# A change to a kernel

A Trainium2 kernel in Tile. Each change is traced through the code before it is run; then its result is given, and at the end why.

## The inputs

From the reference program:

~~~python
D_MODEL = 1024
BATCH = 1
SEQ = 1024
DEPTH = 2
DEC_BATCH = 1
DEC_SEQ = 256
PAST_LEN = 128
GRID_W = 64
HEAD_DIM = 64
N_Q_HEADS = 8
N_KV_HEADS = 2
Q_PER_KV = N_Q_HEADS // N_KV_HEADS
Q_WIDTH = N_Q_HEADS * HEAD_DIM
KV_WIDTH = N_KV_HEADS * HEAD_DIM
SG_GROUPS = 8
SG_GROUP_DIM = 64
SG_WIDTH = SG_GROUPS * SG_GROUP_DIM
CHUNK = 128
Q_BLOCK = 128
D_FF = 2048
CONV_W = 3
ROPE_THETA = 10000.0
EPS = 1e-6
IN_WIDTH = Q_WIDTH + 2 * KV_WIDTH + 2 * SG_WIDTH + 2 * D_MODEL
kernel_name = "hybrid_gqa_gmlp_convffn_encoder"
_drawn_inputs = setup_inputs
def setup_inputs(seed: int = 0) -> dict:
    key = jax.random.key(seed)
    ks = jax.random.split(key, 20)
    f32 = jnp.float32
    def nrm(k, shape, fan_in):
        return jax.random.normal(k, shape, f32) * (fan_in ** -0.5)
    def gain(k, shape):
        return 1.0 + 0.02 * jax.random.normal(k, shape, f32)
    return {
        "x_prompt": jax.random.normal(ks[0], (BATCH, SEQ, D_MODEL), f32),
        "x_sample": jax.random.normal(ks[1], (DEC_BATCH, DEC_SEQ, D_MODEL), f32),
        "attn_norm_g": gain(ks[2], (DEPTH, D_MODEL)),
        "w_in": nrm(ks[3], (DEPTH, D_MODEL, IN_WIDTH), D_MODEL),
        "q_norm_g": gain(ks[4], (DEPTH, HEAD_DIM)),
        "k_norm_g": gain(ks[5], (DEPTH, HEAD_DIM)),
        "sg_norm_g": gain(ks[6], (DEPTH, SG_WIDTH)),
        "sg_w": nrm(ks[7], (DEPTH, SG_GROUPS, CHUNK, CHUNK), CHUNK),
        "sg_b": gain(ks[8], (DEPTH, SG_GROUPS, CHUNK)),
        "w_branch_a": nrm(ks[9], (DEPTH, Q_WIDTH, D_MODEL), Q_WIDTH),
        "w_branch_b": nrm(ks[10], (DEPTH, SG_WIDTH, D_MODEL), SG_WIDTH),
        "w_mix_out": nrm(ks[11], (DEPTH, D_MODEL, D_MODEL), D_MODEL),
        "ffn_norm_g": gain(ks[12], (DEPTH, D_MODEL)),
        "w_up": nrm(ks[13], (DEPTH, D_MODEL, 2 * D_FF), D_MODEL),
        "conv_w": nrm(ks[14], (DEPTH, CONV_W, 2 * D_FF), CONV_W),
        "conv_b": 0.02 * jax.random.normal(ks[15], (DEPTH, 2 * D_FF), f32),
        "w_down": nrm(ks[16], (DEPTH, D_FF, D_MODEL), D_FF),
        "final_norm_g": gain(ks[17], (D_MODEL,)),
    }
def setup_inputs(seed=0):
    import zlib
    import numpy as np
    out = dict(_drawn_inputs(seed))
    spreads = {}
    factors = {'attn_norm_g': 2.934,
     'q_norm_g': 8.0,
     'k_norm_g': 8.0,
     'sg_norm_g': 5.447,
     'sg_b': 5.84,
     'ffn_norm_g': 2.788,
     'conv_b': 2.707,
     'final_norm_g': 2.871}
    for name, (base, spread) in spreads.items():
        noise = np.random.default_rng([zlib.crc32(name.encode()), seed]).standard_normal(out[name].shape)
        drawn = base * np.exp(spread * noise) if base else spread * noise
        out[name] = __import__('jax').numpy.asarray(drawn.astype(out[name].dtype))
    for name, factor in factors.items():
        out[name] = (out[name] * factor).astype(out[name].dtype)
    return out
~~~

## The kernel

This version passes the check below. Parts that the changes do not touch are left out, as marked.

~~~python
import math
from contextlib import ExitStack
import numpy as np
import concourse.bass as bass
import concourse.tile as tile
from concourse import mybir
from concourse._compat import with_exitstack
from concourse.masks import make_identity
F32 = mybir.dt.float32
F32R = mybir.dt.float32r
AF = mybir.ActivationFunctionType
ALU = mybir.AluOpType
AX = mybir.AxisListType
P = 128
D = 1024
S_P, S_S = 1024, 256
NT = S_P + S_S
DEPTH = 2
TILE_ORDER = "mmmmmmAmm2A1t"
LAST_ORDER = "mmmmmmmAm21tAAu3AAv"
DFF = 2048
HD = 64
NH = 8
GRID_W = 64
EPS = 1e-6
GO = (0, 512, 1024)
GN = (512, 512, 256)
GORDER = (2, 0, 1)
NTILE = NT // P
TILES_PER_LAYER = 94
MIX_TILES = 46
SPLITS_PER_LAYER = MIX_TILES + 22 * 4 + 4
CQ, CK, CV, CU, CVS, CGA, CGB = 0, 512, 640, 768, 1280, 1792, 2816
C_ATT, C_FFN, C_FIN, C_SG, C_CW, C_CB = 0, 16, 32, 40, 48, 48 + 192
NCV = 48 + 192 + 64
class FM:
    def __init__(self, alloc, nk, dt, name):
        self.nk, self.dt, self.name, self.alloc = nk, dt, name, alloc
        self.slots = [None, None, None]
    def per(self, g):
        return min(self.nk, 2 if g < 2 else 4)
    def make(self, g):
        if self.slots[g] is None:
            per = self.per(g)
            self.slots[g] = [
                self.alloc([P, per, GN[g]], self.dt, f"{self.name}_{g}_{i}")
                for i in range(self.nk // per)
            ]
        return self
    def slot(self, g, i):
        return self.slots[g][i]
    def ch(self, g, k):
        per = self.per(g)
        return self.slots[g][k // per][:, k % per, :]
    def tok(self, t, k):
        g = min(t // 4, 2)
        o = t * P - GO[g]
        return self.ch(g, k)[:, o : o + P]
class FMR:
    def __init__(self, hi, lo, per=2):
        self.h, self.l, self.per, self.n = hi, lo, per, per * len(hi)
    def hi(self, k):
        return self.h[k // self.per][:, k % self.per]
    def lo(self, k):
        return self.l[k // self.per][:, k % self.per]
class SOp:
    def __init__(self, alloc, np, name):
        self.alloc, self.np, self.name = alloc, np, name
        self.a, self.b, self.c, self.d = ([None] * np for _ in range(4))
        self.s = None
    def pair(self, x, i):
        t = getattr(self, x)
        t[i] = [self.alloc([P, 2, 512], F32R, f"{self.name}{x}{j}{i}") for j in "hl"]
        return t[i]
    def b22(self, i):
        self.d[i] = self.alloc([P, 2, 512], F32R, f"{self.name}d{i}")
        return self.d[i]
    def sample(self):
        n = self.np // 2
        self.s = [[self.alloc([P, 4, 256], F32R, f"{self.name}s{j}{i}") for i in range(n)] for j in "hl"]
        return self.s
    def get(self, what, i):
        if what == "B22":
            return self.d[i][:, 0], self.d[i][:, 1]
        t, j = {"B11": ("a", 0), "B21": ("a", 1), "T1": ("b", 0), "T4": ("b", 1), "T3": ("c", 0), "T2": ("c", 1)}[what]
        h, l = getattr(self, t)[i]
        return h[:, j], l[:, j]
    def smp(self, k):
        return self.s[0][k // 4][:, k % 4], self.s[1][k // 4][:, k % 4]
LEFT = {"A11": (0, 0), "A21": (0, 1), "A12": (1, 0), "A22": (1, 1), "S2": (2, 0), "S3": (2, 1), "S4": (3, 0), "S1": (3, 1)}
@with_exitstack
def encoder_trunk(ctx, tc, xT, wts, sgw, sgb, cvec, qkg, rope, yT):
    nc = tc.nc
    ctx.enter_context(tc.manual_schedule())
    cpool = ctx.enter_context(tc.tile_pool(name="cpool", bufs=1))
    spool = ctx.enter_context(tc.tile_pool(name="spool", bufs=48))
    tpool = ctx.enter_context(tc.tile_pool(name="tpool", bufs=5))
    smpool = ctx.enter_context(tc.tile_pool(name="smpool", bufs=4))
    dpool = ctx.enter_context(tc.tile_pool(name="dpool", bufs=1, space=bass.MemoryType.DRAM))
    psum = []
    def psum_layout(doubles):
        while psum:
            psum.pop().release()
        if doubles is None:
            return
        for n, bufs in (("p2", doubles), ("p1", 8 - 2 * doubles)):
            if bufs:
                psum.append(
                    tc.alloc_tile_pool(name=n, bufs=bufs, space=bass.MemoryType.PSUM, reuse_waits="tile")
                )
    psum_layout(2)
    def salloc(shape, dt, name):
        return spool.tile(shape, dt, name=name, tag="s")
    def talloc(shape, dt, name):
        return tpool.tile(shape, dt, name=name, tag="t")
    def two():
        return psum[0].tile([P, S_P], F32, name="two", tag="two")
    def one():
        return psum[-1].tile([P, 512], F32, name="one", tag="one")
    ident = cpool.tile([P, P], F32, name="ident")
    make_identity(nc, ident)
    ones_r = cpool.tile([P, P], F32R, name="ones_r")
    ones = ones_r.bitcast(F32)
    nc.vector.memset(ones, 1.0)
    warm = cpool.tile([P, 1], F32, name="warm")
    nc.scalar.activation(out=warm, in_=ones[:, 0:1], func=AF.Identity)
    nhalf = cpool.tile([P, 16], F32, name="nhalf")
    nc.vector.memset(nhalf, -0.5)
    cv = cpool.tile([P, NCV], F32, name="cv")
# ... lines 130 to 138 left out
    class Weights:
        def __init__(self):
            self.nst = 0
            self.nsp = 0
            self.st = {}
            self.hl = {}
            self.summed = None
            self.ahead = 3
        def fetch(self, upto):
            while self.nst < min(upto, DEPTH * TILES_PER_LAYER):
                for _ in self.fetch_parts(1):
                    pass
        def fetch_parts(self, parts):
            i = self.nst
            t = spool.tile([P, 1024], F32, name=f"st{i}", tag="s")
            self.st[i] = t
            self.nst += 1
            n = 1024 // parts
            for j in range(parts):
                c = slice(j * n, (j + 1) * n)
                nc.sync.dma_start(out=t[:, c], in_=wts[i][:, c])
                yield
        def presum(self, eng=None):
            kind, r = plan[self.nsp]
            if kind != "c" or self.summed == r:
                return
            self.summed = r
            eng = eng or nc.gpsimd
            ta, tb = self.st[r], self.st[r + 1]
            a11, a21, a12, a22 = ta[:, :512], ta[:, 512:], tb[:, :512], tb[:, 512:]
            eng.tensor_tensor(out=a22, in0=a21, in1=a22, op=ALU.add)
            eng.tensor_tensor(out=a21, in0=a11, in1=a21, op=ALU.subtract)
            eng.tensor_tensor(out=a11, in0=a22, in1=a11, op=ALU.subtract)
            eng.tensor_tensor(out=a12, in0=a12, in1=a11, op=ALU.subtract)
        def split(self, engs, parts=1):
# ... lines 174 to 182 left out
            hi = spool.tile([P, 1024], F32R, name=f"wh{i}", tag="s")
            lo = spool.tile([P, 1024], F32R, name=f"wl{i}", tag="s")
# ... lines 185 to 187 left out
            for j in range(parts):
# ... lines 189 to 195 left out
                yield
        def ensure(self, upto, engs=None):
            while self.nsp < min(upto, len(plan)):
                for _ in self.split(engs or (nc.gpsimd,)):
                    pass
        def __getitem__(self, i):
            return self.hl[i]
    W = Weights()
    both = (nc.vector, nc.gpsimd)
    def wk(i, j, n):
        hi, lo = W[i]
        return hi[:, j * n : (j + 1) * n], lo[:, j * n : (j + 1) * n]
    def mm3(out, whi, wlo, mhi, mlo, start, stop, more=False):
        nc.tensor.matmul(out=out, lhsT=whi, rhs=mhi, start=start, stop=False, skip_group_check=more)
        nc.tensor.matmul(out=out, lhsT=whi, rhs=mlo, start=False, stop=False, skip_group_check=more)
        nc.tensor.matmul(out=out, lhsT=wlo, rhs=mhi, start=False, stop=stop, skip_group_check=more)
    def split_hi(out, in_):
        nc.scalar.copy(out=out, in_=in_)
    def split_lo(out, in_, hi, eng):
        eng.tensor_tensor(out=out, in0=in_, in1=hi.bitcast(F32), op=ALU.subtract)
    def rsqrt_small(dst, src, n):
        nc.gpsimd.tensor_tensor(out=dst, in0=src, in1=nhalf[:, :n], op=ALU.pow)
    deferred = []
    def pop_deferred():
        if deferred:
            deferred.pop(0)()
    def flush_deferred():
        while deferred:
            deferred.pop(0)()
    rstd_t = cpool.tile([P, 16], F32, name="rstd_t")
    class Norm:
        def __init__(self, x, gcol, hhi, hlo):
            self.x, self.gcol, self.hhi, self.hlo = x, gcol, hhi, hlo
            self.acc, self.diag = {}, {}
            self.rb = None
        def parts(self, g, k):
            self.hhi.make(g)
            self.hlo.make(g)
            xs, hi = self.x.ch(g, k), self.hhi.ch(g, k)
            gk = cv[:, self.gcol + k : self.gcol + k + 1]
            nc.scalar.activation(out=hi, in_=xs, func=AF.Identity, scale=gk)
            nc.vector.scalar_tensor_tensor(
                out=self.hlo.ch(g, k), in0=xs, scalar=gk, in1=hi.bitcast(F32),
                op0=ALU.mult, op1=ALU.subtract,
            )
        def squares(self, g, i, eng=None, later=False):
            n = GN[g]
            eng = eng or nc.gpsimd
            sq = talloc([P, 2, n], F32, f"sq{i}")
            if g < 2:
                src = self.x.slot(g, i)
            else:
                src = self.x.slot(2, i // 2)[:, 2 * (i % 2) : 2 * (i % 2) + 2, :]
            nc.scalar.activation(out=sq, in_=src, func=AF.Square)
            if i == 0:
                self.acc[g] = sq
            def add():
                acc = self.acc[g]
                if i > 0:
                    eng.tensor_tensor(out=acc, in0=acc, in1=sq, op=ALU.add)
                if i == 3:
                    eng.tensor_tensor(out=acc[:, 0], in0=acc[:, 0], in1=acc[:, 1], op=ALU.add)
            if later:
                return add
            add()
        def pair(self, g, i):
            if self.hhi is not None:
                self.parts(g, 2 * i)
                self.parts(g, 2 * i + 1)
            self.squares(g, i)
        def stat(self, g):
            n = GN[g]
            nt = n // P
            acc = self.acc.pop(g)
            ps = one()[:, :n]
            nc.tensor.matmul(out=ps, lhsT=ones, rhs=acc[:, 0], start=True, stop=True)
            own = acc[:, 1].rearrange("p (t n) -> p t n", n=P)
            nc.vector.tensor_tensor(
                out=own, in0=ps.rearrange("p (t n) -> p t n", n=P),
                in1=ident.unsqueeze(1).to_broadcast([P, nt, P]), op=ALU.mult,
            )
            v = smpool.tile([P, 4], F32, name="nv", tag="nv")[:, :nt]
            nc.vector.tensor_reduce(out=v, in_=own, axis=AX.X, op=ALU.add)
            nc.vector.tensor_scalar(
                out=v, in0=v, scalar1=1.0 / D, scalar2=EPS, op0=ALU.mult, op1=ALU.add
            )
            rsqrt_small(rstd_t[:, 4 * g : 4 * g + nt], v, nt)
        def spread(self, g):
            nt = GN[g] // P
            r = rstd_t[:, 4 * g : 4 * g + nt]
            r2 = smpool.tile([P, 2, 4], F32R, name="r2", tag="r2")
            nc.vector.tensor_copy(out=r2[:, 0, :nt], in_=r)
            nc.vector.tensor_tensor(
                out=r2[:, 1, :nt], in0=r, in1=r2[:, 0, :nt].bitcast(F32), op=ALU.subtract
            )
            self.diag[g] = d = talloc([P, 2, nt, P], F32R, "diag")
            for j in range(2):
                nc.vector.tensor_tensor(
                    out=d[:, j], in0=ident.unsqueeze(1).to_broadcast([P, nt, P]),
                    in1=r2[:, j, :nt].bitcast(F32).unsqueeze(2).to_broadcast([P, nt, P]), op=ALU.mult,
                )
        def bcast(self, g):
            n = GN[g]
            ps = one()[:, :n]
            d = self.diag.pop(g)
            for j in range(2):
                nc.tensor.matmul(
                    out=ps, lhsT=ones_r, rhs=d[:, j].rearrange("p a b -> p (a b)"),
                    start=(j == 0), stop=(j == 1),
                )
            if self.rb is None:
                self.rb = talloc([P, NT], F32, "rstd_b")
            nc.scalar.copy(out=self.rb[:, GO[g] : GO[g] + n], in_=ps)
# ... lines 309 to 326 left out
    def feature_group(ps, g, wb, ahi, alo, nk):
        out = ps[0][:, GO[g] : GO[g] + GN[g]] if g < 2 else ps[1][:, : GN[2]]
        for k in range(nk):
            whi, wlo = wb(k)
            mm3(out, whi, wlo, ahi.ch(g, k), alo.ch(g, k), k == 0, k == nk - 1)
    def feature_chunk(wb, ahi, alo, nk, order=GORDER):
        ps = (two(), one())
        for g in order:
            feature_group(ps, g, wb, ahi, alo, nk)
        return ps
    def times(out, ps, in1):
        return [
            lambda: nc.vector.tensor_tensor(out=out[:, :S_P], in0=ps[0], in1=in1[:, :S_P], op=ALU.mult),
            lambda: nc.vector.tensor_tensor(
                out=out[:, S_P:], in0=ps[1][:, :S_S], in1=in1[:, S_P:], op=ALU.mult
            ),
        ]
    def run(fs):
        for f in fs:
            f()
    def token_rows(ps, t, wi, per, n):
        for k in range(8):
            token_k(ps, t, k, wi, per, n)
            yield k
    def token_k(ps, t, k, wi, per, n):
        whi, wlo = wk(wi + k // per, k % per, n)
        nc.tensor.matmul(out=ps, lhsT=hhi.tok(t, k), rhs=whi, start=(k == 0), stop=False)
        nc.tensor.matmul(out=ps, lhsT=hhi.tok(t, k), rhs=wlo, start=False, stop=False)
        nc.tensor.matmul(out=ps, lhsT=hlo.tok(t, k), rhs=whi, start=False, stop=(k == 7))
    def move_x(src, dst, xx, g, load, only=None):
        per = xx.per(g)
        for i in range(8 // per) if only is None else (only,):
            d = (src if load else dst)[i * per * P : (i + 1) * per * P, GO[g] : GO[g] + GN[g]].rearrange(
                "(c p) n -> p c n", p=P
            )
            if load:
                nc.sync.dma_start(out=xx.slot(g, i), in_=d)
            else:
                nc.sync.dma_start(out=d, in_=xx.slot(g, i))
    x = FM(salloc, 8, F32, "x0")
    hhi, hlo = FM(salloc, 8, F32R, "hh0"), FM(salloc, 8, F32R, "hl0")
    norm = Norm(x, C_ATT, hhi, hlo)
# ... lines 369 to 393 left out
    for l in range(DEPTH):
# ... lines 395 to 397 left out
        else:
            xs_dram = dpool.tile([D, NT], F32, name="xspill")
# ... lines 400 to 402 left out
        sgw_t = spool.tile([P, 1024], F32, name="sgw_t", tag="s")
        nc.sync.dma_start(out=sgw_t, in_=sgw[l])
        sgb_t = spool.tile([P, 4, P], F32, name="sgb_t", tag="s")
# ... lines 406 to 409 left out
        def vs_mm(t, last=False):
            vps[t] = one()
            for k in token_rows(vps[t], t, wb0, 2, 512):
                if last and k % 2 == 1:
                    W.ensure(wb0 + 4 + k // 2 + 1, both)
        def vs_post(t):
# ... lines 416 to 420 left out
            ss = smpool.tile([P, 1], F32, name="vss", tag="vss")
            nc.scalar.activation(out=sq, in_=dst, func=AF.Square, accum_out=ss)
            v = smpool.tile([P, 1], F32, name="vv", tag="vv")
# ... lines 424 to 426 left out
            r = smpool.tile([P, 1], F32, name="vr", tag="vr")
# ... lines 428 to 530 left out
        for c in range(8):
# ... lines 532 to 543 left out
            d = dpool.tile([P, NT], F32, name=f"tbd{l}_{c}")
# ... lines 545 to 548 left out
        for i in range(2):
            r = spool.tile([P, 2, 8, HD], F32, name=f"rope{i}", tag="s")
# ... lines 551 to 561 left out
        for c in range(8):
# ... lines 563 to 567 left out
            d = dpool.tile([P, NT], F32, name=f"gad{l}_{c}")
            nc.sync.dma_start(out=d, in_=sg)
            ga_d.append(d)
        def rope1(src, nh, i, t, tmp):
# ... lines 572 to 575 left out
            ss = smpool.tile([P, 8], F32, name="qss", tag="qss")
            r = smpool.tile([P, 8], F32, name="qr", tag="qr")
# ... lines 578 to 602 left out
        def rope2(ts, r, nh):
            t1, sq = ts
            nc.gpsimd.tensor_tensor(out=t1, in0=t1, in1=sq, op=ALU.add)
            t3 = t1.rearrange("p (h d) -> p h d", d=HD)
            nc.gpsimd.tensor_tensor(
                out=t3, in0=t3, in1=r.unsqueeze(2).to_broadcast([P, nh, HD]), op=ALU.mult
            )
            return t3
# ... lines 611 to 616 left out
        def first_queries(a, b):
            a.ps, b.ps = one(), one()
            for h in range(2):
                for job in (a, b):
                    for k in range(4 * h, 4 * h + 4):
                        token_k(job.ps, job.t, k, qi, 2, 512)
                    if h == 1 or job is b:
                        yield
        class QTile:
            def __init__(self, t):
                self.t = t
            def mm(self):
                self.ps = one()
                for _ in token_rows(self.ps, self.t, qi, 2, 512):
                    yield
            def s1(self):
                tmp = talloc([P, 1280], F32, "rt")
                self.t3, self.r = rope1(self.ps, NH, 0, self.t, tmp)
            def s2(self):
                self.t3 = rope2(self.t3, self.r, NH)
# ... lines 637 to 655 left out
            def __init__(self, t):
                self.t = t
            def mm(self):
                self.ps = one()
                for _ in token_rows(self.ps[:, :256], self.t, kvi, 4, 256):
                    pass
# ... lines 662 to 681 left out
            def s2(self):
                self.t3 = rope2(self.t3, self.r, 2)
# ... lines 684 to 700 left out
        class Unit:
            def __init__(self, t, hp):
                self.t, self.hp, self.kv = t, hp, hp // 2
                self.nk = 1024 if t < 8 else 256
                self.p, self.m, self.s = [None, None], [None, None], [None, None]
                self.ps = [None, None]
                self.pT = None
            def scores(self, a):
# ... lines 709 to 717 left out
                m = smpool.tile([P, 1], F32, name="mx", tag="mx")
# ... lines 719 to 722 left out
            def expo(self, a):
# ... lines 724 to 729 left out
                s = smpool.tile([P, 1], F32, name="sm", tag="sm")
# ... lines 731 to 735 left out
            def scale(self, a):
                r = smpool.tile([P, 1], F32, name="rs", tag="rs")
                nc.vector.reciprocal(out=r, in_=self.s[a])
                p = self.p[a][:, : self.nk]
                nc.gpsimd.tensor_scalar(
                    out=p, in0=p, scalar1=r, scalar2=1.0, op0=ALU.mult, op1=ALU.mult
                )
            def transposes(self, a):
                nb = self.nk // P
                if self.pT is None and self.t >= 8:
                    pt = talloc([P, 2, 2, 256], F32R, "pTs")
                    self.pT = [[pt[:, 0], pt[:, 1]]]
                elif self.pT is None:
                    self.pT = []
                    for b in range(0, nb, 4):
# ... lines 751 to 754 left out
                for b in range(0, nb, 4):
# ... lines 756 to 761 left out
                    hi = self.pT[b // 4][0][:, :, a * P : (a + 1) * P]
                    lo = self.pT[b // 4][1][:, :, a * P : (a + 1) * P]
                    nc.scalar.copy(out=hi, in_=ps[:, :n])
                    nc.vector.tensor_tensor(
                        out=lo, in0=ps[:, :n], in1=hi.bitcast(F32), op=ALU.subtract
                    )
            def pv(self, part):
                nb = self.nk // P
                if part == 0:
                    self.po = one()[:, :256]
                for b in range(nb * part // 2, nb * (part + 1) // 2):
                    kt = b if self.t < 8 else 8 + b
                    lhsT = vG[kt // 4][:, kt % 4, self.kv]
                    for j in range(2):
                        nc.tensor.matmul(
                            out=self.po, lhsT=lhsT, rhs=self.pT[b // 4][j][:, b % 4],
                            start=(b == 0 and j == 0), stop=(b == nb - 1 and j == 1),
                        )
            def out1(self):
                ps = self.po
                self.ot = ot = smpool.tile([P, 2, P], F32, name="ot", tag="ot", bufs=2)
                nc.scalar.copy(out=ot[0:64, 0], in_=ps[64:128, 0:128])
                nc.scalar.copy(out=ot[64:128, 0], in_=ps[0:64, 128:256])
            def out2(self):
                ps, ot = self.po, self.ot
                for a in range(2):
                    rows = slice(64 * a, 64 * a + 64)
                    nc.vector.tensor_tensor(
                        out=ot[rows, 1], in0=ps[rows, a * P : (a + 1) * P], in1=ot[rows, 0], op=ALU.add
                    )
            def out3(self):
                ot = self.ot
                g = min(self.t // 4, 2)
                ohi.make(g)
                olo.make(g)
                hi = ohi.tok(self.t, self.hp)
                nc.scalar.copy(out=hi, in_=ot[:, 1])
                nc.gpsimd.tensor_tensor(
                    out=olo.tok(self.t, self.hp), in0=ot[:, 1], in1=hi.bitcast(F32), op=ALU.subtract
                )
# ... lines 802 to 804 left out
        def stage(f, n):
            if n < nh:
                u, a = heads[n]
                f(u, a)
        def attention_step(n):
# ... lines 810 to 818 left out
            if n % 2 == 1:
                stage(Unit.scale, n + 1)
            if n >= 6 and n % 2 == 0:
                heads[n - 6][0].out3()
            if n >= 3:
                heads[n - 3][0].pv(1 - n % 2)
            if n >= 5 and n % 2 == 1:
                heads[n - 5][0].out2()
            if n >= 4 and n % 2 == 0:
                heads[n - 4][0].out1()
            stage(Unit.transposes, n)
            stage(Unit.expo, n + 2)
        W.ensure(qi + 2)
        jobs = [KVTile(t) for t in torder] + [QTile(t) for t in torder]
        n = NTILE
        for i, job in enumerate(jobs[:n]):
# ... lines 835 to 839 left out
            job.s1()
        W.ensure(qi + 4, both)
        mm = first_queries(jobs[n], jobs[n + 1])
        next(mm)
# ... lines 844 to 853 left out
        def do(c, i):
            nonlocal step
            if c == "m":
                if i not in mms:
                    mms[i] = jobs[i].mm()
                next(mms[i])
            elif c in "tu":
                jobs[i - 2].tr()
            elif c == "v":
                jobs[i - 1].tr()
            elif c in "23":
                jobs[i - 1].s2()
            elif c == "1":
                jobs[i].s1()
            elif i >= n + 3:
                attention_step(step)
                step += 1
# ... lines 871 to 878 left out
        for n in range(step, nh):
            attention_step(n)
            if 24 <= n < 40:
                if n % 4 == 0:
                    prep = W.split((nc.gpsimd,), 4)
                next(prep)
        units[-3].out3()
# ... lines 886 to 890 left out
        def last_pv():
            u = units[-1]
            u.pv(0)
            u.pv(1)
            u.out1()
            u.out2()
            u.out3()
        x = FM(salloc, 8, F32, f"xm{l}")
        gates = {}
        def load_gates(c):
            a = talloc([P, NT], F32, "ga_s")
            b = talloc([P, NT], F32, "tb_s")
            nc.sync.dma_start(out=a, in_=ga_d[c])
            nc.sync.dma_start(out=b, in_=tb_d[c])
            gates[c] = (a, b)
        def operand(n, name):
            out = []
            for g in range(2):
                out.append(FMR([salloc([P, 2, 512], F32R, f"{name}h{g}") for _ in range(n // 2)],
                               [salloc([P, 2, 512], F32R, f"{name}l{g}") for _ in range(n // 2)]))
            s2 = [salloc([P, 2, 2, 256], F32R, f"{name}2") for _ in range(n // 2)]
            out.append(FMR([a[:, 0] for a in s2], [a[:, 1] for a in s2]))
            return out
        def put(op, k, buf):
            for g in range(3):
                src = buf[:, GO[g] : GO[g] + GN[g]]
                split_hi(op[g].hi(k), src)
                split_lo(op[g].lo(k), src, op[g].hi(k), nc.gpsimd)
        def merge(c, tile_i, op, k, later, mid=None):
            ps = (two(), one())
            for g in (2, 0, 1):
                if g == 1 and mid is not None:
                    mid()
                feature_group(ps, g, lambda k: wk(tile_i, (c % 2) * 4 + k, P), ohi, olo, 4)
            a, b = gates.pop(c)
            def fin():
                put(op, k, a)
                if c + 2 < 8:
                    load_gates(c + 2)
            fs = times(a, ps, a) + [
                lambda: nc.gpsimd.tensor_tensor(out=a, in0=a, in1=b, op=ALU.add),
                fin,
            ]
            if later:
                deferred.extend(fs)
            else:
                run(fs)
        def accumulate(op, g, oc, wblock, xx):
            ps = one()[:, : GN[g]]
            n = op[g].n
            for k in range(n):
                whi, wlo = wblock(oc, k)
                mm3(ps, whi, wlo, op[g].hi(k), op[g].lo(k), k == 0, k == n - 1)
            dst = xx.ch(g, oc)
            nc.vector.tensor_tensor(out=dst, in0=dst, in1=ps, op=ALU.add)
            pop_deferred()
        def round_mid(op, tile_i, xx):
            wblock = lambda oc, k: wk(tile_i + oc // 4, (oc % 4) * 2 + k, P)
            for oc in range(8):
                for g in range(3):
                    accumulate(op, g, oc, wblock, xx)
                if oc % 4 == 3:
                    W.ensure(tile_i + oc // 4 + 4)
            flush_deferred()
        def round_last(op, tile_i, xx, nm, final=False, hook=None, order=None):
            n = op[0].n
            per = 8 // n
            wblock = lambda oc, k: wk(tile_i + oc // per, (oc % per) * n + k, P)
            W.ensure(tile_i + n)
            order = order or ((0, 1, 2) if final else GORDER)
            eng = nc.vector if final else nc.gpsimd
            add = None
            for gi, g in enumerate(order):
                p = order[gi - 1] if gi else None
                for oc in range(8):
                    accumulate(op, g, oc, wblock, xx)
                    if add is not None:
                        add()
                        add = None
                    if hook is not None:
                        hook(gi, g, oc)
                        if gi == 2 and oc % per == per - 1:
                            W.ensure(tile_i + 4 + oc // per + 1, (nc.vector,))
                        continue
                    if final and gi and oc == 2:
                        nm.stat(p)
                        nm.spread(p)
                    if final and gi and oc == 3 + gi:
                        nm.bcast(p)
                        deferred.extend(nm.finish(p, yT))
                    if not final and gi == 1 and oc == 4:
                        nm.stat(p)
                    if oc % 2 == 1:
                        if nm.hhi is not None:
                            nm.parts(g, oc - 1)
                            nm.parts(g, oc)
                        if final:
                            add = nm.squares(g, oc // 2, eng, True)
                        elif gi > 0:
                            nm.squares(g, oc // 2, eng)
                    if not final and gi == 0 and oc == 7:
                        for i in range(4):
                            nm.squares(g, i, eng)
                    if not final and gi == 2 and oc == 1:
                        nm.spread(order[0])
                    if gi == 2 and oc % per == per - 1:
                        W.ensure(tile_i + 4 + oc // per + 1, (nc.vector,))
            if final:
                add()
                pop_deferred()
                nm.stat(2)
                flush_deferred()
                nm.spread(2)
                nm.bcast(2)
                run(nm.finish(2, yT))
            flush_deferred()
        load_gates(0)
        for g in range(3):
            x.make(g)
            move_x(xs_dram, None, x, g, True)
        wi = wb0 + 34
        m0 = operand(2, "m0")
        merge(0, wi, m0, 0, False, mid=last_pv)
        load_gates(1)
        units = heads = None
        merge(1, wi, m0, 1, False)
        W.ensure(wi + 4)
        m1 = operand(2, "m1")
        merge(2, wi + 1, m1, 0, False)
        merge(3, wi + 1, m1, 1, True)
        W.ensure(wi + 5)
        round_mid(m0, wi + 2, x)
        m0 = None
        m2 = operand(4, "m2")
        for c in range(4, 8):
            merge(c, wi + 4 + (c - 4) // 2, m2, c - 4, c == 7)
            if c % 2 == 1:
                W.ensure(wi + 8 + (c - 4) // 2)
        round_mid(m1, wi + 6, x)
        kG = vG = qT = m1 = None
        norm = Norm(x, C_FFN + 8 * l, None, None)
        hop = SOp(salloc, 4, "h")
        xs2 = dpool.tile([D, NT], F32, name="xmid")
        def hnorm(g, k):
            xk = x.ch(g, k)
            nc.vector.scalar_tensor_tensor(
                out=xk, in0=xk, scalar=cv[:, norm.gcol + k : norm.gcol + k + 1],
                in1=norm.rb[:, GO[g] : GO[g] + GN[g]], op0=ALU.mult, op1=ALU.mult,
            )
        def split2(t, src, eng):
            split_hi(t[0], src)
            split_lo(t[1], src, t[0], eng)
        def h_sample(i):
            for k in range(4 * i, 4 * i + 4):
                hnorm(2, k)
            if i == 0:
                hop.sample()
            split2((hop.s[0][i], hop.s[1][i]), x.slot(2, i), nc.gpsimd)
        def h_pair(g, i):
            for k in (2 * i, 2 * i + 1):
                hnorm(g, k)
        def split_both(t, src):
            split_hi(t[0], src)
            return [
                lambda j=j, e=e: split_lo(t[1][:, j], src[:, j], t[0][:, j], e)
                for j, e in ((0, nc.vector), (1, nc.gpsimd))
            ]
        def b22(o, i, op, eng):
            d = op.b22(i)
            split_hi(d[:, 0], o[:, 1])
            split_lo(d[:, 1], o[:, 1], d[:, 0], eng)
        def sums_first(e, o, eng):
            eng.tensor_tensor(out=e[:, 0], in0=o[:, 0], in1=e[:, 0], op=ALU.subtract)
            eng.tensor_tensor(out=o[:, 0], in0=o[:, 1], in1=o[:, 0], op=ALU.subtract)
            eng.tensor_tensor(out=o[:, 1], in0=o[:, 1], in1=e[:, 0], op=ALU.subtract)
        def sum_t4(e, o, eng):
            eng.tensor_tensor(out=e[:, 1], in0=e[:, 1], in1=o[:, 1], op=ALU.subtract)
        def h_hook(gi, g, oc):
            i = oc // 2
            if oc % 2 == 1 and not (g == 2 and oc % 4 == 1):
                move_x(None, xs2, x, g, False, only=i if g < 2 else oc // 4)
            if oc % 2 == 1:
                norm.squares(g, i, nc.vector if gi == 2 else nc.gpsimd)
            if gi == 1:
                if oc == 3:
                    norm.stat(1)
                elif oc == 4:
                    norm.spread(1)
                elif oc == 6:
                    norm.bcast(1)
                elif oc == 7:
                    h_pair(1, 0)
            elif gi == 2:
                if oc == 0:
                    h_pair(1, 1)
                elif oc == 1:
                    norm.stat(2)
                    h_pair(1, 2)
                elif oc == 2:
                    norm.spread(2)
                    h_pair(1, 3)
                elif oc == 3:
                    norm.bcast(2)
                    h_sample(0)
                elif oc == 4:
                    h_sample(1)
                elif oc < 7:
                    for q in (2 * oc - 10, 2 * oc - 9):
                        b22(x.slot(1, q), q, hop, nc.gpsimd)
        W.ahead = 4
        round_last(m2, wi + 8, x, norm, hook=h_hook, order=(1, 2, 0))
        wi += 12
        m2 = ohi = olo = None
        class Product:
            def __init__(self, v, b0, op):
                self.v, self.b0, self.op = v, b0, op
                self.x = self.y = self.z = self.s = None
            def w(self, what, i):
                t, half = LEFT[what]
                hi, lo = W[self.v[t]]
                o = half * 512 + (self.b0 + i) * P
                return hi[:, o : o + P], lo[:, o : o + P]
            def mm(self, out, left, right, more=False):
                for i in range(self.op.np):
                    whi, wlo = self.w(left, i)
                    bhi, blo = self.op.get(right, i)
                    mm3(out, whi, wlo, bhi, blo, not more and i == 0, i == self.op.np - 1, more)
            def first(self):
                self.x, self.y = one(), one()
                for i in range(self.op.np):
                    for out, left, right in ((self.x, "A11", "B11"), (self.y, "A12", "B21")):
                        mm3(out, *self.w(left, i), *self.op.get(right, i), i == 0, i == self.op.np - 1)
            def direct_steps(self):
                self.s = one()
                n = 2 * self.op.np
                for m, ws in enumerate((("A11", "A12"), ("A21", "A22"))):
                    out = self.s[:, 256 * m : 256 * m + 256]
                    for k in range(n):
                        mm3(out, *self.w(ws[k % 2], k // 2), *self.op.smp(k), k == 0, k == n - 1)
                        if k % (n // 2) == n // 2 - 1:
                            yield
            def direct(self):
                for _ in self.direct_steps():
                    pass
            def p6(self):
                self.mm(self.x, "S2", "T2", True)
            def p5(self):
                self.z = one()
                self.mm(self.z, "S1", "T1")
            def p7(self):
                self.mm(self.x, "S3", "T3", True)
            def p4(self):
                self.mm(self.y, "A22", "T4")
            def p3(self):
                self.mm(self.z, "S4", "B22", True)
        final = l == DEPTH - 1
        actd = dpool.tile([DFF, NT], F32, name="actd")
        class Up:
            def __init__(self, j, v):
                self.j, self.p = j, Product(v, 0, hop)
                self.raw = [None, None]
                self.raw_s = None
                self.dst = [None, None]
                self.tap = [None, None]
            def alloc_raw(self, m):
                if self.raw[m] is None:
                    if self.j == 0:
                        t = talloc([P, NT], F32, "raw")
                        self.raw[m] = t[:, :S_P]
                    else:
                        self.raw[m] = salloc([P, S_P], F32, "raw")
                return self.raw[m]
            def part(self, m, half):
                return self.alloc_raw(m)[:, 512 * half : 512 * half + 512]
            def snap(self, m, half):
                nc.scalar.copy(out=self.part(m, half), in_=self.p.x)
            def add(self, m, half, ps, src=None):
                o = self.part(m, half)
                nc.vector.tensor_tensor(out=o, in0=o if src is None else src, in1=ps, op=ALU.add)
            def sample(self):
                if self.raw_s is None:
                    self.raw_s = salloc([P, 2, S_S], F32, "raw_s")
                nc.scalar.copy(out=self.raw_s, in_=self.p.s.rearrange("p (m n) -> p m n", n=S_S))
            def c22(self):
                self.snap(1, 0)
                self.add(1, 1, self.p.z, self.part(1, 0))
            def c21(self):
                self.add(1, 0, self.p.y)
            def c12(self):
                self.add(0, 1, self.p.z)
            def conv(self, m):
                c = self.j + 16 * m
                c0 = C_CW + l * 96 + c
                w0, w1, w2 = (cv[:, c0 + 32 * i : c0 + 32 * i + 1] for i in range(3))
                bias = cv[:, C_CB + l * 32 + c : C_CB + l * 32 + c + 1]
                d = self.dst[m] = talloc([P, NT], F32, "conv")
                r, rs = self.raw[m], self.raw_s[:, m]
                nc.scalar.activation(out=d[:, :S_P], in_=r, func=AF.Identity, scale=w1, bias=bias)
                nc.scalar.activation(out=d[:, S_P:], in_=rs, func=AF.Identity, scale=w1, bias=bias)
                self.tap[m] = (w0, w2)
            def taps(self, m):
                d, r, rs = self.dst[m], self.raw[m], self.raw_s[:, m]
                for src, o, n in ((r, 0, S_P), (rs, S_P, S_S)):
                    for shift, w in ((-1, self.tap[m][0]), (1, self.tap[m][1])):
                        a, b = (1, n) if shift < 0 else (0, n - 1)
                        nc.vector.scalar_tensor_tensor(
                            out=d[:, o + a : o + b], in0=src[:, a + shift : b + shift], scalar=w,
                            in1=d[:, o + a : o + b], op0=ALU.mult, op1=ALU.add,
                        )
                self.raw[m] = None
            def gelu(self):
                nc.scalar.activation(out=self.dst[0], in_=self.dst[0], func=AF.Gelu_apprx_tanh)
            def act(self):
                g, v = self.dst
                nc.vector.tensor_tensor(out=v, in0=v, in1=g, op=ALU.mult)
                nc.sync.dma_start(out=actd[self.j * P : (self.j + 1) * P], in_=v)
                self.dst = self.raw_s = None
        class Round:
            def __init__(self, r, alloc):
                self.r, self.alloc = r, alloc
                self.op = SOp(salloc, 2, f"a{r}")
            def load(self):
                rows = slice(4 * self.r * P, (4 * self.r + 4) * P)
                self.e = [self.alloc([P, 2, 512], F32, "ae") for _ in range(2)]
                self.o = [self.alloc([P, 2, 512], F32, "ao") for _ in range(2)]
                self.sm = salloc([P, 4, S_S], F32, "as")
                for i in range(2):
                    for t, o in ((self.e[i], 0), (self.o[i], 512)):
                        rr = slice((4 * self.r + 2 * i) * P, (4 * self.r + 2 * i + 2) * P)
                        nc.sync.dma_start(out=t, in_=actd[rr, o : o + 512].rearrange("(c p) n -> p c n", p=P))
                nc.sync.dma_start(out=self.sm, in_=actd[rows, S_P:].rearrange("(c p) n -> p c n", p=P))
            def sample(self):
                s = self.op.sample()
                split2((s[0][0], s[1][0]), self.sm, nc.vector)
            def a(self, i):
                split2(self.op.pair("a", i), self.e[i], nc.vector)
            def sums(self, i):
                b22(self.o[i], i, self.op, nc.vector)
                sums_first(self.e[i], self.o[i], nc.vector)
                sum_t4(self.e[i], self.o[i], nc.vector)
            def b(self, i):
                split2(self.op.pair("b", i), self.e[i], nc.vector)
            def c(self, i):
                split2(self.op.pair("c", i), self.o[i], nc.vector)
            def direct(self):
                n = f"a{self.r}"
                g = [[[None] * 2, [None] * 2] for _ in range(2)]
                def step(h, i):
                    t = [salloc([P, 2, 512], F32R, f"{n}{j}{h}{i}") for j in "hl"]
                    g[h][0][i], g[h][1][i] = t
                    split2(t, (self.e, self.o)[h][i], nc.vector)
                self.sample()
                for h in range(2):
                    for i in range(2):
                        step(h, i)
                return [FMR(*g[0]), FMR(*g[1]), FMR(self.op.s[0], self.op.s[1], 4)]
        v0 = wi
        psum_layout(0)
        def group_tiles(j):
            return [v0 + i for i in ((0, 1, 4, 5), (2, 3, 6, 7))[j]] if j < 2 else [v0 + 4 * j + i for i in range(4)]
        ups = [Up(j, group_tiles(j)) for j in range(2)]
        d0, d1 = (u.p.direct_steps() for u in ups)
        W.presum()
        next(d0)
        next(d0)
        norm.stat(0)
        next(d0)
        next(d0)
        norm.spread(0)
        next(d1)
        norm.bcast(0)
        for _ in d1:
            pass
        los = []
        for i in range(4):
            h_pair(0, i)
            run(los)
            los = split_both(hop.pair("a", i), x.slot(0, i))
        run(los)
        for u in ups:
            u.p.first()
            u.snap(0, 0)
            u.sample()
        W.ensure(v0 + 5)
        los = []
        for i in range(4):
            sums_first(x.slot(0, i), x.slot(1, i), nc.vector)
            run(los)
            los = split_both(hop.pair("c", i), x.slot(1, i))[::-1]
        run(los)
        W.ensure(v0 + 6)
        los = []
        for i in range(4):
            sum_t4(x.slot(0, i), x.slot(1, i), nc.gpsimd)
            run(los)
            los = split_both(hop.pair("b", i), x.slot(0, i))
        run(los)
        W.ensure(v0 + 7)
        x = None
        for u in ups:
            u.add(0, 0, u.p.y)
        prev = None
        rounds = [Round(r, salloc if r == 0 else talloc) for r in range(4)]
        for j in range(16):
            v = v0 + 4 * j
            if j < 2:
                u = ups[j]
            else:
                u = Up(j, group_tiles(j))
                u.p.first()
                u.p.direct()
            if j > 0:
                prev.conv(0)
                prev.conv(1)
                if j > 1:
                    u.snap(0, 0)
                    W.ensure(v + 4)
                prev.taps(0)
                prev.gelu()
                if j > 1:
                    u.add(0, 0, u.p.y)
                prev.taps(1)
                prev.act()
                if j > 1:
                    u.sample()
                W.ensure(v + 5)
            if j == 15:
                rounds[0].load()
                for i in range(2):
                    rounds[0].a(i)
                rounds[0].sample()
            u.p.p6()
            u.snap(0, 1)
            u.p.p5()
            u.p.p7()
            u.c22()
            W.ensure(v + (8 if j == 0 else 6))
            W.presum()
            u.p.p4()
            u.c21()
# ... lines 1331 to 1343 left out
        prev.conv(1)
        W.ensure(v0 + 68)
        prev.taps(0)
        prev.gelu()
        prev.taps(1)
        prev.act()
        hop = prev = u = None
        def add_x(g, k, ps):
            dst = x.ch(g, k)
            nc.vector.tensor_tensor(out=dst, in0=dst, in1=ps, op=ALU.add)
        wi = v0 + 64
        last = None
        for r in range(3):
            rd = rounds[r]
            nx = rounds[r + 1]
            for q in range(2):
                ps = [Product(range(wi, wi + 4), 2 * m, rd.op) for m in range(2)]
                for m, p in enumerate(ps):
                    k = 4 * q + 2 * m
# ... lines 1363 to 1367 left out
                    add_x(2, k + 1, p.s[:, 256:])
                    if q == 0 and m == 0:
                        nx.load()
                    if m == 0:
                        W.ensure(wi + 4)
                W.ensure(wi + 5)
                if q == 1 and r < 2:
                    for i in range(2):
                        nx.b(i)
                for m, p in enumerate(ps):
# ... lines 1378 to 1384 left out
                    if m == 1:
                        W.ensure(wi + 6)
                        W.presum()
                        if q == 1 and r < 2:
                            for i in range(2):
                                nx.c(i)
# ... lines 1391 to 1394 left out
                    add_x(1, k, p.z)
                if q == 0 and r < 2:
                    for i in range(2):
                        nx.a(i)
                    nx.sample()
                    for i in range(2):
                        nx.sums(i)
                elif q == 1 and r == 2:
                    last = nx.direct()
                wi += 4
        if not final:
            hhi, hlo = FM(salloc, 8, F32R, "hhn"), FM(salloc, 8, F32R, "hln")
# ... lines 1407 to 1410 left out
        rounds = rd = nx = None
        round_last(last, wi, x, norm, final)
        psum_layout(None if final else 2)
        last = None
# ... lines 1415 to 1417 left out
    def cols(w, c0, n, ks):
        return w[ks, :, c0 : c0 + n].transpose(1, 0, 2).reshape(P, -1)
    def kblock(w, c0):
        return cols(w, c0, P, slice(0, 8))
# ... lines 1422 to 1425 left out
    def branch(w, c):
        w4 = w.reshape(4, P, D)
        return np.concatenate([cols(w4, (c + j) * P, P, slice(0, 4)) for j in range(2)], axis=1)
# ... lines 1429 to 1438 left out
    def rnd(w, r):
        wr = w.reshape(-1, P, D)[2 * r : 2 * r + 2]
        a = wr.reshape(2, P, 8, P).transpose(1, 2, 0, 3)
        return [a[:, :4].reshape(P, 1024), a[:, 4:].reshape(P, 1024)]
# ... lines 1443 to 1448 left out
    def last4(w):
        w = w.transpose(1, 2, 0, 3)
        return [w[:, 2 * i : 2 * i + 2].reshape(P, 1024) for i in range(4)]
    out.extend(last4(wm.reshape(8, P, 8, P)[4:]))
    def group(w, ks, ms):
        for par in range(2):
            blocks = [
                w[k[par], :, m[j] * P : (m[j] + 1) * P] for j in range(2) for m in ms for k in ks
            ]
            out.append(np.concatenate(blocks, axis=1))
# ... lines 1459 to 1468 left out
def _rope_tables():
    half = HD // 2
    t = np.arange(S_P)
    freq = np.float32(10000.0) ** (-np.arange(0, half, 2).astype(np.float32) / np.float32(half))
    freq = freq.astype(np.float32)
    ar = (t // GRID_W).astype(np.float32)[:, None] * freq[None, :]
    ac = (t % GRID_W).astype(np.float32)[:, None] * freq[None, :]
    cos = np.concatenate([np.cos(ar), np.cos(ar), np.cos(ac), np.cos(ac)], axis=1)
    sin = np.concatenate([-np.sin(ar), np.sin(ar), -np.sin(ac), np.sin(ac)], axis=1)
    tab = np.stack([cos, sin]).astype(np.float32).reshape(2, 8, P, HD)
    return np.ascontiguousarray(tab.transpose(2, 0, 1, 3))
# ... lines 1480 to 1495 left out
    def fcol(v):
        return v.reshape(-1, P).T
# ... lines 1498 to 1512 left out
_INS = ["xT", "wts", "sgw", "sgb", "cvec", "qkg", "rope"]
def kernel(**inputs):
# ... lines 1515 to 1522 left out
    for name in _INS:
        arr = lay[name]
        arrays[f"in_{name}_dram"] = arr
        args.append(
            nc.dram_tensor(f"in_{name}_dram", arr.shape, mybir.dt.from_np(arr.dtype), kind="ExternalInput").ap()
        )
    args.append(nc.dram_tensor("out_0_dram", (D, NT), F32, kind="ExternalOutput").ap())
# ... lines 1530 to 1538 left out
~~~

## The check

Each version is built for the chip and then run in the instruction-level simulator with its race detector on. The run must end, and the outputs must be finite and agree with the reference within bounds. A version can fail by a data race, a semaphore race, a deadlock, NaN or inf, wrong values, a read of memory that it has not written, or a refusal by the build. The simulator fills memory that was never written with NaN and refuses most reads of bytes that still belong to an earlier tile. Tile gives a tile its slot at its first write; tiles of one tag take their slots in the order in which the code first writes them, while other ready work may be reordered; a deadlock over slots is found when the kernel is built. The race detector takes semaphore waits and drains, with what follows from them, as order. Queue order serves between TensorE's matmuls and transposes, except in the row-tile case below; on another engine it does not order a compute instruction's write after an earlier compute instruction's read, whatever the distance. It also counts as data races, when nothing orders them, two engines on one PSUM bank and 32-partition quadrant, reads included; two matmuls from different row tiles of one tiling mode into one bank and quadrant; and two Pool instructions in which different Q7 cores both read or both write the same 16 partitions, the cores being counted from each operand's start partition. A wait on an engine's compute instruction covers its earlier compute instructions. Most reads of SBUF or PSUM bytes last written under another tensor's name are refused, padding included.

## Change 1, to the kernel above

~~~diff
--- before.py
+++ after.py
@@ -969,8 +969,6 @@
                         add = None
                     if hook is not None:
                         hook(gi, g, oc)
-                        if gi == 2 and oc % per == per - 1:
-                            W.ensure(tile_i + 4 + oc // per + 1, (nc.vector,))
                         continue
                     if final and gi and oc == 2:
                         nm.stat(p)
@@ -1070,33 +1068,39 @@
             if oc % 2 == 1 and not (g == 2 and oc % 4 == 1):
                 move_x(None, xs2, x, g, False, only=i if g < 2 else oc // 4)
             if oc % 2 == 1:
-                norm.squares(g, i, nc.vector if gi == 2 else nc.gpsimd)
-            if gi == 1:
-                if oc == 3:
+                norm.squares(g, i, nc.gpsimd if gi == 2 and oc < 4 else nc.vector)
+            if gi == 0:
+                if oc % 2 == 1:
+                    W.ensure(wi + 13 + i)
+                if oc == 7:
+                    W.presum()
+            elif gi == 1:
+                if oc == 1:
                     norm.stat(1)
+                elif oc == 3:
+                    norm.spread(1)
                 elif oc == 4:
-                    norm.spread(1)
-                elif oc == 6:
                     norm.bcast(1)
-                elif oc == 7:
-                    h_pair(1, 0)
-            elif gi == 2:
+                    W.ensure(wi + 17)
+                elif oc > 5:
+                    h_pair(1, oc - 6)
+            else:
                 if oc == 0:
-                    h_pair(1, 1)
-                elif oc == 1:
                     norm.stat(2)
                     h_pair(1, 2)
-                elif oc == 2:
+                elif oc == 1:
                     norm.spread(2)
                     h_pair(1, 3)
-                elif oc == 3:
+                elif oc == 2:
                     norm.bcast(2)
                     h_sample(0)
-                elif oc == 4:
+                elif oc == 3:
                     h_sample(1)
-                elif oc < 7:
-                    for q in (2 * oc - 10, 2 * oc - 9):
+                elif oc < 6:
+                    for q in (2 * oc - 8, 2 * oc - 7):
                         b22(x.slot(1, q), q, hop, nc.gpsimd)
+                    if oc == 5:
+                        W.ensure(wi + 18)
         W.ahead = 4
         round_last(m2, wi + 8, x, norm, hook=h_hook, order=(1, 2, 0))
         wi += 12
@@ -1250,7 +1254,6 @@
             return [v0 + i for i in ((0, 1, 4, 5), (2, 3, 6, 7))[j]] if j < 2 else [v0 + 4 * j + i for i in range(4)]
         ups = [Up(j, group_tiles(j)) for j in range(2)]
         d0, d1 = (u.p.direct_steps() for u in ups)
-        W.presum()
         next(d0)
         next(d0)
         norm.stat(0)
@@ -1269,22 +1272,24 @@
         run(los)
         for u in ups:
             u.p.first()
-            u.snap(0, 0)
-            u.sample()
-        W.ensure(v0 + 5)
         los = []
         for i in range(4):
             sums_first(x.slot(0, i), x.slot(1, i), nc.vector)
+            sum_t4(x.slot(0, i), x.slot(1, i), nc.gpsimd)
             run(los)
             los = split_both(hop.pair("c", i), x.slot(1, i))[::-1]
         run(los)
-        W.ensure(v0 + 6)
-        los = []
+        ups[0].snap(0, 0)
         for i in range(4):
-            sum_t4(x.slot(0, i), x.slot(1, i), nc.gpsimd)
-            run(los)
-            los = split_both(hop.pair("b", i), x.slot(0, i))
-        run(los)
+            e = x.slot(0, i)
+            h, lo = hop.pair("b", i)
+            for j, eng in ((0, nc.vector), (1, nc.gpsimd)):
+                split_hi(h[:, j], e[:, j])
+                split_lo(lo[:, j], e[:, j], h[:, j], eng)
+        for u in ups:
+            u.sample()
+        ups[1].snap(0, 0)
+        W.presum(nc.vector)
         W.ensure(v0 + 7)
         x = None
         for u in ups:
~~~

### Trace

1. The diff, in order.
 - `round_last`: the hooked path loses its `gi == 2` `W.ensure` on Vector.
 - `h_hook`: engines for `squares` change. `ensure(wi+13..16)` and `presum()` move into `gi == 0`. `stat/spread/bcast(1)` move to oc 1/3/4, with `ensure(wi+17)` at oc 4. `h_pair`, `stat/spread/bcast(2)`, `h_sample` and `b22` each run earlier, and `ensure(wi+18)` is added. Touched: pool tags `s` and `t`, `smpool`'s `nv` and `r2`, and PSUM `one`.
 - After `ups` is built: `W.presum()` is removed.
 - Transform section: `snap`/`sample` are delayed, `sum_t4` is fused into the c loop, the b split is written out, and `W.presum(nc.vector)` is added before `ensure(v0 + 7)`.

2. Which `wi` does the hook see? `round_last(m2, wi + 8, ...)` runs before `wi += 12`, so `tile_i = wi+8` and `v0 = wi+12`. The old targets were `tile_i + 4 + oc // 2 + 1`, that is wi+13, 14, 15, 16. The new `wi + 13 + i` at oc 1, 3, 5, 7 gives the same four numbers. wi+17 is v0+5 and wi+18 is v0+6, the two `ensure` targets that the third section drops. No split is lost.

3. Presum. `presum` acts only if `plan[self.nsp]` has kind "c". The old call came with nsp = wi+16 = v0+4; the new one at gi 0, oc 7 follows `ensure(wi+16)`, so nsp is the same. Per `group_tiles`, group 0 owns v0+0, 1, 4, 5 and group 1 owns v0+2, 3, 6, 7, so the raw tiles of both groups are already split when their sums overwrite them. The added `presum(nc.vector)` comes with nsp = v0+6, group 1's first sum. Its `st[r]`, `st[r+1]` were needed for v0+2, v0+3. Operands are fp32 SBUF tiles on the full 128 partitions, legal on Vector. A later call for that r returns through `self.summed == r`. The body of `split` is partly left out; the plan index alone decides here.

4. Data order in the hook, order (1, 2, 0).
 - gi 0: x group 1 is accumulated; at each odd oc `move_x` stores slot i, then `squares` reads it. At oc 7, i = 3 closes `acc[1]`.
 - gi 1: oc 1 `stat(1)` pops that acc, oc 3 `spread(1)` makes `diag[1]`, oc 4 `bcast(1)` makes `rb`. `h_pair(1, oc - 6)` at oc 6, 7 covers pairs 0, 1, after `rb` and after the stores.
 - gi 2: oc 0 `stat(2)` with pair 2 (group 2 squares ended at gi 1, oc 7); oc 1 `spread(2)` with pair 3; oc 2 `bcast(2)`, then `h_sample(0)`; oc 3 `h_sample(1)`.
 - `b22` at oc 4 gives q 0, 1 and at oc 5 q 2, 3, all after the four pairs.
 Could in-place `hnorm` spoil the residual in `xs2`? `move_x` is written in the code first for every slot concerned (group 2 at gi 1, oc 3 and 7), and Tile orders that write after the read.

5. Engine changes in `squares`: acc is built partly on Vector, partly on Pool. Each add reads and writes tiles that Tile tracks, so semaphores join them. Group 0: i = 0, 1 select Pool, i = 2, 3 Vector. The sums keep their order.

6. Tag `t`, five slots. Worst point gi 1, oc 3 to 4: `acc[2]`, one `sq`, the diag and `rb`, four in all. In gi 2, oc 1 to 2: `acc[0]`, the diag, `rb`; `acc[2]` ended with `stat(2)`. Merge 7's gates were flushed in `round_mid(m1)`. It fits.

7. Tag `s`, 48 slots: does splitting v0..v0+3 early starve it? Does a tile end with its last accessor, or with the Python name? `norm.x` still refers to x after `x = None`, and by-name lifetimes would exceed 48 in the passing code, so last access counts. R is the raw weight tiles held.
 - gi 0, end: x 10, m2 10, m2 weights 8, new hi/lo 8: 36 + R.
 - gi 1, oc 4: m2's group 1 part is gone, new pairs 10: x 10 + m2 6 + 8 + 10 = 34 + R.
 - gi 2, oc 5: x 8, m2 4, m2 weights at most 4, new 12, `hop.s` 4, `hop.d` 4: 36 + R.
 - Pair "a" done: x 8, weights 12, s 4, d 4, a 8: 36 + R.
 The fetch count sits in an unprinted line, but `ahead` is 4, and the four raw tiles of two groups plus that lead give about 8, so about 44.

8. Tag `s`, later. After both `first()` calls, tiles v0+0 and v0+2 (A11, A21) have no more readers; weights are 8. After the c loop: x 4, weights 8, s 4, d 4, a 8, c 8 = 36 + R. In the b loop the peak is 41 + R at i = 3, then 40 + R. `raw_s` twice and `ups[1].raw` make 43 + R. The old code held those three through its b loop, peaking at 44 + R with the same nsp. After `ensure(v0 + 7)` both orders reach the same set. The delay lowers pressure, and no slot cycle appears.

9. PSUM under `psum_layout(0)`: eight single banks. Delayed `snap`/`sample` keep s0, s1, x0, y0, x1, y1: six. With the stat and bcast tiles counted as well it is eight at most. Next comes p6 into `self.x` with `more=True`: both snaps precede the j loop, so each snapshot still holds the bare first product. `p5`'s new bank comes after the `sample` reads. No two open groups share a bank, which the Trainium skill's PSUM page names as the hazard for accumulation flags; `direct_steps`' two halves of one bank run in sequence, as before.

10. `sum_t4` fused. `sums_first` writes e0, o0, o1; `sum_t4` does e1 = e1 - o1 on Pool. Does the c split depend on e? It reads `x.slot(1, i)` only, which `sum_t4` only reads. Had e1 and o1 any pending old reader? The "a" splits and `b22` come earlier in the code, and Tile adds the waits across Vector, Scalar and Pool. Values match the old order.

11. The b split: `h, lo = hop.pair("b", i)` unpacks the two-element list. Per j, `split_hi(h[:, j], e[:, j])` writes on Scalar, then `split_lo` subtracts `h[:, j].bitcast(F32)` on Vector or Pool. Each `lo[:, j]` is written before `T1` (j 0) and `T4` (j 1) are read by p5 and p4. Pool's operands all start at partition 0, so its cores keep to their own 16 partitions. This replaces the `split_both` form with the same bytes.

12. Removed waits: none was explicit; all ordering is Tile's. Sync queue: fetch DMAs now precede some `move_x` stores. Could one block on a slot whose release needs a later store? By step 7 slots are free at that point, and any release comes from earlier code.

13. Weighing: no fault followed from a step. The riskiest new access is the early split of v0..v0+5 while m2's weights still live, closed by the count 36 + R under 48 in step 7; next comes the delayed `snap`, closed by its place ahead of `u.p.p6()`. The unprinted fetch depth in `split` leaves a little doubt. The forecast is that the check will be passed.

Verdict before the run: it passes the check (chance of passing: 86 in 100).

### Result

The version passed the check.

## Why change 1 passed

A near version deadlocked:

~~~text
DeadlockException: Deadlock detected!
Tile hbh2_8531 (needed by I-8533, InstTensorCopy from kernel.py::213) is waiting for a slot of tag 's' of pool 'spool' (bufs=48); all of that tag's slots are held by hah0_8411, hah1_8418, hah2_8425, hah3_8432, hal0_8412, hal1_8419, hal2_8426, hal3_8433, hbh0_8523, hbh1_8527, hbl0_8524, hbl1_8528, hch0_8492, hch1_8500, hch2_8508, hch3_8516, hcl0_8493, hcl1_8501, hcl2_8509, hcl3_8517, hd0_8219, hd1_8222, hd2_8243, hd3_8246, hsh0_8175, hsh1_8176, hsl0_8177, hsl1_8178, st48_7799, st49_7801, st50_8049, st51_8253, wh47_7870, wh49_7943, wh50_8045, wh51_8249, wl47_7871, wl49_7944, wl50_8046, wl51_8250 [cut]
[cut]
~~~

From that version to this one:

~~~diff
--- before.py
+++ after.py
@@ -1276,4 +1276,5 @@
         for i in range(4):
             sums_first(x.slot(0, i), x.slot(1, i), nc.vector)
+            sum_t4(x.slot(0, i), x.slot(1, i), nc.gpsimd)
             run(los)
             los = split_both(hop.pair("c", i), x.slot(1, i))[::-1]
@@ -1283,12 +1284,7 @@
             e = x.slot(0, i)
             h, lo = hop.pair("b", i)
-            split_hi(h[:, 0], e[:, 0])
-            split_lo(lo[:, 0], e[:, 0], h[:, 0], nc.vector if i % 2 else nc.gpsimd)
-        for i in range(4):
-            e = x.slot(0, i)
-            sum_t4(e, x.slot(1, i), nc.vector)
-            h, lo = hop.b[i]
-            split_hi(h[:, 1], e[:, 1])
-            split_lo(lo[:, 1], e[:, 1], h[:, 1], nc.gpsimd)
+            for j, eng in ((0, nc.vector), (1, nc.gpsimd)):
+                split_hi(h[:, j], e[:, j])
+                split_lo(lo[:, j], e[:, j], h[:, j], eng)
         for u in ups:
             u.sample()
~~~

The place that decides is the `b` section on the 48 slots of tag `s`. Two lines keep it right: `sum_t4(x.slot(0, i), x.slot(1, i), nc.gpsimd)` inside the `c` loop, and the loop over both `j` directly after `hop.pair("b", i)`. The first makes the `c` split the last reader of `x.slot(1, i)`, so its four slots are free by the `b` loop. The second frees `x.slot(0, i)` in the same trip that takes two slots.

Count: weights 8, `s` 4, `d` 4, `a` 8, `c` 8 make 32. The message shows four raw tiles, `st48` to `st51`, so 36. With four `x` slots that is 40, the `b` trips peak at 45, and two `raw_s` plus `ups[1]`'s `raw` make 47.

The near version put `sum_t4` in a second loop behind all four `pair("b", i)` calls, so all eight `x` slots waited on it. 36 + 8 + 4 for `hbh0`, `hbl0`, `hbh1`, `hbl1` is 48, and `hbh2` waits. The message prints 40 holders; the eight cut off are likely those `x` slots. The rule comes from the account of Tile under "The check" (first writes within a tag follow code order), from `tc.manual_schedule()`, which keeps `sum_t4` on Vector behind the first loop's `split_lo`, and from the message.

On a chip. No chip run of this version is shown, and a pass in the simulator leaves that open.

The trace in hindsight. The forecast was right. Step 8 decided it: its 41 + R peak in the `b` loop and 43 + R afterwards are the correct counts, and step 10 placed the fused `sum_t4`.

Step 7 is false in "give about 8, so about 44". The ids show `st48` and `st49` made before `wh47`, `st50` beside `wh50` and `st51` beside `wh51`, so R was 4 and the total 40. That figure was a guess over the unprinted part of `split`; carried into step 8 it would give 49, over the limit, and step 8 never put in a number.

Step 13 ranks the early split riskiest; it leaves eight slots spare, the `b` section one. The pass settles the doubt about fetch depth.

To carry over. When a change reorders in-place sums and splits in a nearly full slot tag, find each source tile's last reader and count slots at every new first write, with the prefetched tiles as a number. A source whose last reader comes after a later allocation loop keeps its slot through that whole loop if that reader depends on the loop's writes or, under `tc.manual_schedule()`, stands behind them in its engine's written order.
